# A change to a kernel

A Trainium2 kernel in raw Bass. Each change is traced through the code before it is run; then its result is given, and at the end why.

## The inputs

From the reference program:

~~~python
D_MODEL = 1024
BATCH = 1
SEQ = 512
DEPTH = 1
CTX_LEN = 256
GRID_W = 64
CHUNK = 64
N_DIR = 2
GLA_HEADS = 4
GLA_DK = 64
GLA_DV = 128
GLA_RANK = 16
GLA_TAU = 16.0
GLA_QK = GLA_HEADS * GLA_DK
GLA_V = GLA_HEADS * GLA_DV
GDN_HEADS = 4
GDN_DK = 128
GDN_DV = 128
GDN_QK = GDN_HEADS * GDN_DK
GDN_V = GDN_HEADS * GDN_DV
CONV_K = 3
CONV_CH = 2 * GDN_QK + GDN_V
EPS = 1e-6
SPLIT_SIZES = (GLA_QK, GLA_QK, GLA_V, GLA_V, N_DIR * GLA_RANK,
               GDN_QK, GDN_QK, GDN_V, GDN_V, N_DIR * GDN_HEADS, N_DIR * GDN_HEADS,
               2 * D_MODEL)
D_IN = sum(SPLIT_SIZES)
HG_HEADS = 8
HG_DK = 128
HG_DV = 128
HG_WIDTH = HG_HEADS * HG_DK
MA_INNER = 2 * D_MODEL
MA_HEAD_DIM = 64
MA_HEADS = MA_INNER // MA_HEAD_DIM
MA_GROUPS = 8
MA_STATE = 128
MA_CONV = 5
MA_XB = MA_INNER + MA_GROUPS * MA_STATE
MA_XBC = MA_XB + MA_GROUPS * MA_STATE
PEER_HEADS = 8
PEER_NKEYS = 128
PEER_EXPERTS = PEER_NKEYS * PEER_NKEYS
PEER_TOPK = 16
PEER_DKEY = 256
PEER_BLOCK = 128
def setup_inputs(seed=0):
    out = dict(first_inputs(seed))
    for name, value in second_inputs(seed + 1).items():
        if name != "x":
            out[name + "_2"] = value
    return out
def setup_inputs(seed=0):
    import zlib
    import numpy as np
    out = dict(_drawn_inputs(seed))
    spreads = {}
    factors = {'ctx': 3.447,
     'c_ctx': 4.854,
     'b_mod': 2.982,
     'norm_g': 2.933,
     'gla_ub': 6.459,
     'gla_onorm': 5.283,
     'gdn_onorm': 6.109,
     'b_gate': 5.736}
    for name, (base, spread) in spreads.items():
        noise = np.random.default_rng([zlib.crc32(name.encode()), seed]).standard_normal(out[name].shape)
        drawn = base * np.exp(spread * noise) if base else spread * noise
        out[name] = __import__('jax').numpy.asarray(drawn.astype(out[name].dtype))
    for name, factor in factors.items():
        out[name] = (out[name] * factor).astype(out[name].dtype)
    return out
~~~

## The kernel

This version passes the check below. Parts that the changes do not touch are left out, as marked.

~~~python
import itertools
from contextlib import ExitStack, contextmanager
import concourse.bass as bass
from concourse import mybir
P = 128
D = 1024
KD = D // P
NCTX, NX = 256, 512
T = NCTX + NX
NC = T // P
C0 = NCTX // P
NXC = NX // P
GRID_W = 64
GRID_H = NX // GRID_W
LEVELS = 7
# ... lines 16 to 21 stand in the diff
AX = mybir.AxisListType
GLA_HEADS, GLA_RANK, GLA_TAU = 4, 16, 16.0
GDN_HEADS = 4
HG_HEADS = 8
MA_GROUPS, MA_HPG, MA_P = 8, 4, 64
MA_TAPS = 5
PEER_HEADS, PEER_KEYS, TOPK = 8, 128, 16
ALPHA = 2.0 ** 0.25
ORDER = (tuple(range(NC)), tuple(range(C0 - 1, -1, -1)) + tuple(range(NC - 1, C0 - 1, -1)))
LAST = (P - 1, 0)
class Core:
    def __init__(self, nc, ctx, dram):
        self.nc, self.ctx, self.dram, self.made = nc, ctx, dram, 0
        self.pool = [ctx.enter_context(nc.semaphore(f"stage_signal_{i}")) for i in range(60)]
    def sbuf(self, name, shape, dtype=F32):
        self.made += 1
        return self.nc.sbuf_tensor(f"{name}_{self.made}", shape, dtype)
    def twin(self, ctx, name, shape, dtype, other):
        first = ctx.enter_context(self.sbuf(name, shape, dtype))
        size = 4
        for n in shape[1:]:
            size *= n
        return first, self.nc.alloc_sbuf_tensor_at(f"{name}_twin_{self.made}", shape, other, offset=self.nc.sbuf_base - size)
    @contextmanager
    def stage(self, *names):
        free, given = iter(self.pool), []
        for name in names:
            given.append([next(free) for _ in range(int(name.split("*")[1]))] if "*" in name else next(free))
        with self.nc.Block() as block:
            yield (block, *given)
        sems = [s for g in given for s in (g if isinstance(g, list) else [g])]
        with self.nc.Block() as block:
            @block.sync
            def _(sp):
                for s in sems:
                    sp.sem_clear(s)
def chain(engine, sem):
    count = [0]
    def link(ins):
        count[0] += 1
# ... lines 62 to 73 stand in the diff
            for a in range(4):
                ins = pe.transpose(ps[:, bank, 8 * n + 2 * a:8 * n + 2 * a + 2], flat[0:2, 512 * n + P * a:512 * n + P * a + P],
                                   ident[0:2, 0:2])
        ins.then_inc(cols_turned, 1)
    return turned
def row_products(pe, ps, cond, w, r, rows_done):
    for j in range(KD):
        mm = pe.matmul(ps[:, r, :], cond[:, j, 0:1].to_broadcast([P, P]), w[:, r, 512 * j:512 * j + 512],
                       start=(j == 0), stop=(j == KD - 1))
    mm.then_inc(rows_done, 1)
def norm_turned(core, k, groups, centre, scale, shift, hT, cond, w, rows, b_rows, w_rows=None, opening=None, b_row_load=None, after=(), extra=()):
    nc, ps = core.nc, k.ps
# ... lines 86 to 89 left out
    with ExitStack() as ctx:
        sb = lambda n, s: ctx.enter_context(core.sbuf(n, s, F32))
# ... lines 92 to 94 left out
        flat, e = (sb("nt_flat", [2, 2 * D]), sb("nt_e", [P, 2, KD, 2])) if opening is not None else (None, None)
        with core.stage("cond_in", "ctx_in", "x_in", "w_in*4", "row_in*2", "small_in", "sig_ready", "silu_ready", "eps_ready",
# ... lines 97 to 131 left out
            def _(dve):
# ... lines 133 to 143 left out
                def scaled(g):
                    for t, src in enumerate(groups[g][0]):
                        i = first[g] + t
                        dve.wait_ge(rstd_ready, i + 1)
                        if centre:
                            dve.wait_ge(mean_ready, i + 1)
                            ins = dve.tensor_scalar(xn[:, i, :], src, st[:, 1, i:i + 1], st[:, 3, i:i + 1], ALU.add, ALU.mult)
                        else:
                            ins = dve.tensor_scalar(xn[:, i, :], src, st[:, 3, i:i + 1], None, ALU.mult)
# ... lines 153 to 286 left out
    ps = k.ps
# ... lines 288 to 291 left out
            def _(pe):
                pe.wait_ge(low_ready, 1)
                for b, (t0, nt) in enumerate(tokens):
                    for j in range(KD):
                        c = slice(P * j, P * j + P)
                        mm = product3(pe, ps[:, b, 0:nt], (wh[:, c], wl[:, c]),
                                      (hT[0][:, j, t0:t0 + nt], hT[1][:, j, t0:t0 + nt]), j == 0, j == KD - 1)
                    mm.then_inc(pe_done, 1)
            @block.scalar
            def _(act):
                act.copy(wh[:], w).then_inc(high_ready, 1)
                for n in range(2):
                    act.copy(k.wh[:, n, :], k.w[:, n, :]).then_inc(after_high, 1)
                for b, (t0, nt) in enumerate(tokens):
                    act.wait_ge(pe_done, b + 1)
                    act.copy(dst[:, t0:t0 + nt], ps[0:dst.shape[0], b, 0:nt])
            @block.vector
            def _(dve):
                dve.wait_ge(high_ready, 1)
                dve.tensor_tensor(wl[:], w, wh[:].bitcast(F32), ALU.subtract).then_inc(low_ready, 1)
                for n in range(2):
                    dve.wait_ge(after_high, n + 1)
                    dve.tensor_tensor(k.wl[:, n, :], k.w[:, n, :], k.wh[:, n, :].bitcast(F32), ALU.subtract)
# ... lines 315 to 317 left out
        def _(act):
            for x, bias, out, scratch, silu in jobs:
                kw = {} if bias is None else {"bias": bias}
                act.activation(scratch if silu else out, x, ACT.Sigmoid, **kw).then_inc(sig_ready, 1)
        @block.vector
        def _(dve):
            for n, (x, bias, out, scratch, silu) in enumerate(jobs):
                dve.wait_ge(sig_ready, n + 1)
                if silu:
                    dve.tensor_tensor(out, x, scratch, ALU.mult).then_inc(done, 1)
def gla_pairs(core, k, hT, alrT, gate, f, dec, yT, delta, ready, base, onward):
    nc, d, ps = core.nc, core.dram, k.ps
    H, LV, DEC, E = GLA_HEADS // 2, LEVELS, 2, 2
    RATE = 1.0 / GLA_TAU
    ALL_T, X_T = ((0, 384), (384, 384)), ((NCTX, NX),)
    K, Q, V0, V1, G0, G1 = range(6)
# ... lines 334 to 336 left out
    with ExitStack() as ctx:
        sb = lambda n, s, dt=F32: ctx.enter_context(core.sbuf(n, s, dt))
# ... lines 339 to 350 left out
        S = sb("gla_S", [P, 2, NXC + 1, P])
        scr = sb("gla_scr", [P, E, NX])
        fs = mix[:].rearrange("p a b t -> p (a b t)")[:, 0:2 * T].rearrange("p (a t) -> p a t", a=2)
        tiles = [(d["w_in_gla"][h][ROW[what]], PART[what]) for h in range(H) for what in range(6)]
# ... lines 355 to 357 left out
        after = lambda h, what: first_lot[6 * h + what + 1]
# ... lines 359 to 378 left out
            def _(sp):
                sp.dma_start(ub[:], d["gla_ub"].rearrange("a p b -> p a b")).then_inc(const_in, 16)
                sp.wait_ge(up_clear, 1)
                for dr in range(2):
                    sp.dma_start(up[GLA_RANK * dr:GLA_RANK * dr + GLA_RANK, :, dr, :],
                                 d["gla_up"][:, dr].rearrange("a r c -> r a c")).then_inc(const_in, 16)
                for n, row in enumerate([t[0] for t in tiles] + onward):
                    if n >= 2:
                        sp.wait_ge(low_ready, n - 1)
                    if n >= 2 or not ready:
                        sp.dma_start(w[:, ring_at(n), :], row.rearrange("p k c -> p (k c)")).then_inc(w_in[n % 2], 16)
                    if n == 1:
                        sp.dma_start(restart[:], d["restart"][:, 0, :]).then_inc(mask_in, 16)
                        sp.dma_start(mask[:], d["pair_bits"]).then_inc(mask_in, 16)
            @block.gpsimd
            def _(pool):
                pool.memset(up[:], 0.0).then_inc(up_clear, 1)
                for h in range(H):
                    pool.wait_ge(cum_ready, 2 * h + 2)
                    for lv in range(1, LV + 1):
                        i, size = level_of(h, lv), 1 << (lv - 1)
                        if i > DEC:
                            pool.wait_ge(mix_ready, i - DEC)
                        ke, qe_ = (halved(dec[:, (i - 1) % DEC, a, :], size) for a in range(2))
                        pool.tensor_tensor(ke, crossed(cums[:, h], size, False, True), crossed(cums[:, h], size, False, False), ALU.subtract)
                        pool.tensor_tensor(qe_, crossed(cums[:, h], size, True, False), crossed(cums[:, h], size, True, True),
                                           ALU.subtract).then_inc(diff_ready, 1)
# ... lines 406 to 423 left out
                def fill(count):
                    for _ in range(count):
                        next(ahead, None)
# ... lines 427 to 813 left out
def gdn_heads(core, k, hT, gates, gate, m1, yT, ready, base, onward):
    nc, d, ps = core.nc, core.dram, k.ps
    H, LV, LOTS = GDN_HEADS, LEVELS, 3
    Q, K, V, G = range(4)
    PART = {Q: ((NCTX, NX),), K: ((0, 384), (384, 384)), V: ((0, 384), (384, 384)), G: ((NCTX, NX),)}
    exp_rows = nc.dram_tensor("gdn_exp_rows", (NC, 2, H, P), F32, kind="Internal").ap()
    with ExitStack() as ctx:
        sb = lambda n, s, dt=F32: ctx.enter_context(core.sbuf(n, s, dt))
# ... lines 822 to 834 left out
        TU = sb("gdn_TU", [P, LOTS, 2, 2, 2, P])
# ... lines 836 to 838 left out
        whole = TU[:]
# ... lines 840 to 852 left out
        tiles = [(d["w_in_gdn"][h][what], PART[what]) for h in range(H) for what in (Q, K, V, G)]
# ... lines 854 to 947 left out
                def fill(count):
                    for _ in range(count):
                        next(ahead, None)
# ... lines 951 to 1485 left out
def merge(core, k, hT, w_dram, nA, nB, aT, bT, gate_bias, mixed, odd_or_gates, first_high, after, gate_row, alpha, xs, beside, base, b_dram=None):
    nc = core.nc
    ps = k.ps
    K, GATES, EARLY, LOT, TOP = nA + nB, 2 * KD, 2, 8, NX
# ... lines 1490 to 1710 left out
def norm_rows(core, k, tiles, centre, g, b, scratch, mod=None, beside=(), bounds=None):
    nc, ps = core.nc, k.ps
    NT = len(tiles)
    with ExitStack() as ctx:
        sq, flat = scratch[:, 0:2 * D].rearrange("p (a c) -> p a c", a=2), None if mod is None else scratch[0:2, 2 * D:4 * D]
        st = ctx.enter_context(core.sbuf("nr_st", [P, 4, NT], F32))
        with core.stage("dsteps", "asteps", "sum_ready", "mean_ready", "rstd_ready", "mod_done", "halves_ready", "cols_turned",
# ... lines 1718 to 1721 left out
            def _(sp):
                for dst, src in beside:
                    sp.dma_start(dst, src).then_inc(beside_in, 16)
                if beside:
                    sp.wait_ge(beside_in, 16 * len(beside))
            @block.vector
            def _(dve):
# ... lines 1729 to 1743 left out
                else:
# ... lines 1745 to 1754 left out
                    for i, x in enumerate(tiles):
                        dve.wait_ge(rstd_ready, i + 1)
                        dve.scalar_tensor_tensor(out=x, in0=x, scalar=st[:, 3, i:i + 1], in1=g, op0=ALU.mult, op1=ALU.mult)
                if mod is not None:
                    cols, b_cols = mod[2], mod[3]
                    dve.wait_ge(cols_turned, 1)
# ... lines 1761 to 1764 left out
            def _(act):
                alink = chain(act, asteps)
                act.preload_act_table_set("natural_log_exp_and_others")
                if bounds is not None:
                    act.wait_ge(diff_ready, 1)
                    act.activation(bounds[0][:], bounds[0][:], ACT.Exp).then_inc(bound_ready, 1)
                    act.activation(bounds[3], bounds[3], ACT.Exp).then_inc(bound_ready, 1)
                for i, x in enumerate(tiles):
                    if centre:
                        act.wait_ge(mean_ready, i + 1)
                    kw = {"bias": st[:, 1, i:i + 1]} if centre else {}
                    alink(act.activation(sq[:, i % 2, :], x, ACT.Square, accum_out=st[:, 2, i:i + 1], **kw))
                    alink(act.activation(st[:, 3, i:i + 1], st[:, 2, i:i + 1], ACT.Ln, bias=k.eps[:, 0:1], scale=1.0 / D))
                    act.activation(st[:, 3, i:i + 1], st[:, 3, i:i + 1], ACT.Exp, scale=-0.5).then_inc(rstd_ready, 1)
# ... lines 1779 to 1790 stand in the diff
    d = dram
    with ExitStack() as ctx:
        core = Core(nc, ctx, dram)
        sbt = lambda n, s, dt=F32: ctx.enter_context(core.sbuf(n, s, dt))
        k = Buffers()
        k.ps = ctx.enter_context(nc.psum_tensor("ps", [P, 8, 512], F32))
        k.ident, k.eps = sbt("ident", [P, P]), sbt("eps", [P, 1])
# ... lines 1798 to 1800 left out
        rows = sbt("rows2", [P, 4, 512])
# ... lines 1802 to 1805 left out
                    def _(sp):
                        sp.dma_start(taps[name], ap).then_inc(kept, 16)
                        sp.wait_ge(kept, 16)
        with ExitStack() as mix:
# ... lines 1810 to 1812 left out
            k.ones, k.incl = sbm("ones", [P, P]), sbm("incl", [P, 2, P])
# ... lines 1814 to 1816 left out
            flat = [a[:].rearrange("p k c -> p (k c)") for a in k.ring]
            k.ring_rows = flat[0]
            k.w, k.wh, k.wl = (flat[a > 0][:, 2 * D * a:2 * D * a + 2 * D].rearrange("p (s c) -> p s c", s=2) for a in range(3))
            first_block(core, k, hT, xs, cols, rows, tap)
            if upto > 1:
                mixer_block(core, k, hT, xs, cols, rows, tap)
        if upto > 2:
            k.ring_rows = None
            experts(core, k, xs, cols, rows, out)
def modulation_tiles(homes, w):
    S, slots, loads, at = 512, [], [], 0
    for home in homes:
        n = home.shape[1] // S
        for i in range(0, n, KD):
# ... lines 1831 to 1835 left out
def first_block(core, k, hT, xs, cols2, rows2, tap):
    nc, d = core.nc, core.dram
    with ExitStack() as ctx:
        sbt = lambda n, s, dt=F32: ctx.enter_context(core.sbuf(n, s, dt))
        cols = sbt("cols", [P, 2 * KD, 2])
        rows = sbt("rows", [P, 2, 512])
# ... lines 1842 to 1865 left out
        with ExitStack() as ctx2:
# ... lines 1867 to 1869 left out
            tmp = sbs("gates_tmp", [P, NC, 8])
# ... lines 1871 to 1909 left out
def top16(dve, link, values, copy, best, index):
# ... lines 1911 to 1914 left out
    each(lambda n: dve.max(best[n][:, 0:8], values[n]))
    each(lambda n: dve.max_index(index[n][:, 0:8], best[n][:, 0:8], values[n]))
# ... lines 1917 to 1924 stand in the diff
ND = P * DENSE
N_DG = ND // TG
# ... lines 1927 to 1938 left out
def route_heads(core, k, x, iota16, chosenT, h_dram, listed, w):
    nc, d, ps = core.nc, core.dram, k.ps
    H, W, R, BANKS = PEER_HEADS, 4, 3, 4
    x_rows, rows_at, rows_gate = listed
    with ExitStack() as ctx:
        sb = lambda n, s, dt=F32: ctx.enter_context(core.sbuf(n, s, dt))
# ... lines 1945 to 1948 left out
        copy, copy2 = sb("pr_copy", [P, 2, NXC, P]), sb("pr_copy2", [P, NXC, 2 * P])
# ... lines 1950 to 1957 left out
        chosen = sb("chosen", [P, NXC, 3, P])
        s1 = sb("pr_s1", [P, NXC, H])
        order = [("q", 0, 0), ("q", 0, 1)]
# ... lines 1961 to 1968 left out
        with core.stage(f"w_in*{W}", "keys_in", "high_ready", "low_ready", "tile_done", "tile_read", "h_ready", "h_stored*3",
# ... lines 1970 to 1994 left out
            def _(pool):
                for n in range(len(order)):
                    pool.wait_ge(high_ready, n + 1)
                    pool.tensor_tensor(wl[:, n % R, :], w[:, n % W, :], wh[:, n % R, :].bitcast(F32),
                                       ALU.subtract).then_inc(low_ready, 1)
# ... lines 2000 to 2042 left out
            def _(act):
# ... lines 2044 to 2070 left out
                for n in range(R):
                    high(n)
# ... lines 2073 to 2086 stand in the diff
            @block.vector
            def _(dve):
                link = chain(dve, dsteps)
                big = [P, NXC, TOPK, TOPK]
                for h in range(H):
# ... lines 2092 to 2104 left out
                    ins = dve.tensor_tensor(chosen[:, :, 2, at], top[:], top[:, :, 0:1].to_broadcast([P, NXC, TOPK]), ALU.subtract)
                    if h == H - 1:
                        ins.then_inc(shift_ready, 1)
# ... lines 2108 to 2122 left out
def spread_gates(core, k, x, chosenT, iota, g_dram, h_dram, w):
    nc, d, ps = core.nc, core.dram, k.ps
# ... lines 2125 to 2127 left out
    with ExitStack() as ctx:
        sb = lambda n, s, dt=F32: ctx.enter_context(core.sbuf(n, s, dt))
        wh, wl = sb("sg_wh", [P, R, KD * P], F32R), sb("sg_wl", [P, R, KD * P], F32R)
        hb = sb("sg_hb", [P, 3, ND])
        one, two = sb("sg_one", [P, OH, P]), sb("sg_two", [P, OH, P])
# ... lines 2133 to 2135 left out
        with core.stage(f"w_in*{W}", "high_ready", "low_ready", "tile_done", "tile_read", "h_ready", "h_stored*3",
# ... lines 2137 to 2165 left out
            def _(dve):
# ... lines 2167 to 2171 left out
                for n in range(quads):
# ... lines 2173 to 2177 left out
                    for a in range(4):
                        t = 4 * n + a
                        ins = dve.tensor_scalar(two[:, t0 + a, :], iota, chosenT[:, 1, t:t + 1], chosenT[:, 2, t:t + 1],
# ... lines 2181 to 2188 left out
            def _(pe):
                ahead = stream(pe, ps, x, wh, wl, R, [ND] * count, low_ready, tile_done, tile_read, BANKS)
                for n in range(quads):
                    pe.wait_ge(hot_ready, n + 1)
                    if n >= 5:
                        pe.wait_ge(g_read, n - 4)
                    for a in range(4):
                        t = (4 * n + a) % OH
                        mm = pe.matmul(ps[:, 3 + n % 5, P * a:P * a + P], one[:, t, :], two[:, t, :], start=True, stop=True)
                    mm.then_inc(g_done, 1)
                    for _ in range(steps_to(n + 1) - steps_to(n)):
                        next(ahead, None)
                for _ in ahead:
                    pass
# ... lines 2203 to 2236 left out
def expert_sums(core, k, x, g_dram, h_dram, listed, acc, xs, gate_row, out):
    nc, d, ps = core.nc, core.dram, k.ps
    M, E, R, UV = N_JG * JG, EARLY_GROUPS * JG, 3, 5
    x_rows, rows_at, rows_gate = listed
    L = M - E - 4
# ... lines 2242 to 2244 left out
        sb = lambda n, s, dt=F32: ctx.enter_context(core.sbuf(n, s, dt))
# ... lines 2246 to 2293 left out
            def _(pool):
                for n in range(P):
                    if n >= UV:
                        pool.wait_ge(row_added, n - UV + 1)
                    pool.indirect_dma_start(uv[:, n % UV, :], None, d["peer_uv"],
                                            bass.IndirectOffsetOnAxis(ap=rows_at[:, n:n + 1], axis=0)).then_inc(uv_in[n % UV], 16)
# ... lines 2300 to 2485 left out
    dims = [ap.ap[0], [2 * size, NX // (2 * size)], [apart, 2]]
# ... lines 2487 to 2489 left out
def gated_heads(core, k, hT, lower, norm_w, oT, dt, loga, par, ready, base, onward):
    nc, d, ps = core.nc, core.dram, k.ps
    H, LV, DEC = HG_HEADS, LEVELS, 2
    PART = (((0, 384), (384, 384)), ((NCTX, NX),))
    with ExitStack() as ctx:
        sb = lambda n, s, dt=F32: ctx.enter_context(core.sbuf(n, s, dt))
# ... lines 2496 to 2508 left out
        S = sb("hg_S", [P, 2, NXC + 1, P])
# ... lines 2510 to 2514 left out
        tiles = [(d["w_in_hg"][h][row], PART[one], dst)
                 for h in range(H)
                 for row, one, dst in ((0, 0, f[:, 0, :]), (1, 0, f[:, 1, :]), (3, 1, q[:, h % 2, :]), (2, 0, v[:]), (4, 1, gate[:]))]
        tiles.append((d["w_in_dt"][0], PART[0], dT))
        FF, FB, Q, V, G = range(5)
# ... lines 2520 to 2532 left out
        with core.stage("w_in*2", "const_in", "high_ready", "low_ready", "lot_done", "evicted", "sig_ready", "f_ready",
# ... lines 2534 to 2543 left out
            def _(sp):
                for n, row in enumerate([t[0] for t in tiles] + onward):
                    if n >= 2:
                        sp.wait_ge(low_ready, n - 1)
                    if n >= 2 or not ready:
                        sp.dma_start(w[:, ring_at(n), :], row.rearrange("p k c -> p (k c)")).then_inc(w_in[n % 2], 16)
                    if n == 1:
                        sp.dma_start(restart[:], d["restart"][:, 0, :]).then_inc(const_in, 16)
                        sp.dma_start(mask[:], d["pair_bits"]).then_inc(const_in, 16)
            @block.gpsimd
            def _(pool):
                def diff(h, lv):
                    i, size = level_of(h, lv), 1 << (lv - 1)
                    if i > DEC:
                        pool.wait_ge(mix_ready, i - DEC)
                    ke, qe_ = (halved(dec[:, (i - 1) % DEC, a, :], size) for a in range(2))
                    pool.tensor_tensor(ke, crossed(cums[:, h % 2], size, False, True), crossed(cums[:, h % 2], size, False, False), ALU.subtract)
                    pool.tensor_tensor(qe_, crossed(cums[:, h % 2], size, True, False), crossed(cums[:, h % 2], size, True, True),
                                       ALU.subtract).then_inc(diff_ready, 1)
                for h in range(H):
                    pool.wait_ge(cum_ready, 2 * h + 2)
                    for lv in range(1, LV + 1):
                        diff(h, lv)
# ... lines 2567 to 2584 left out
                def fill(count):
                    for _ in range(count):
                        next(ahead, None)
# ... lines 2588 to 2807 left out
            def _(dve):
# ... lines 2809 to 2866 left out
                def states(h, dr):
# ... lines 2868 to 2871 left out
                    for i, c in enumerate(ORDER[dr][1:-1], 1):
                        nxt = slot if i < C0 else slot + 1
                        ins = dve.scalar_tensor_tensor(out=S[:, dr, nxt, :], in0=S[:, dr, slot, :], scalar=ebl[:, h % 2, dr, c:c + 1],
# ... lines 2875 to 2955 left out
def ssd_groups(core, k, hT, dt, loga, yz_dram, ready, base, onward):
    nc, d, ps = core.nc, core.dram, k.ps
    G, J = MA_GROUPS, MA_HPG
    PART = (((0, 384), (384, 384)), ((NCTX, NX),))
    with ExitStack() as ctx:
        sb = lambda n, s, dt_=F32: ctx.enter_context(core.sbuf(n, s, dt_))
# ... lines 2962 to 2966 left out
        cw, cb = sb("ma_cw", [P, G, 4, MA_TAPS]), sb("ma_cb", [P, G, 4])
        par = sb("ma_par", [P, G, 2, 2])
        xtok, btok = sb("ma_xtok", [P, NC, 2 * P]), sb("ma_btok", [P, NC, P])
        xdt, xw = sb("ma_xdt", [P, 2, NXC, 2 * P]), sb("ma_xw", [P, NC, 2 * P])
        lcs, exs = sb("ma_lc", [P, 2, 2, NC, J]), sb("ma_ex", [P, 2, 2, NC, J])
        nlc, wf = sb("ma_nlc", [P, 2, NC, J]), sb("ma_wf", [P, 2, NC, J])
        cbm = sb("ma_cbm", [P, 2, NXC, P])
        L, ce = sb("ma_L", [P, 2, J, P]), sb("ma_ce", [P, 2, J, P])
# ... lines 2975 to 2980 stand in the diff
                 for row, dst in ((X0, raw[:, 0, :]), (X1, raw[:, 1, :]), (B, raw[:, 0, :]), (C, raw[:, 1, NCTX:T]),
                                  (Z0, z[:, g % 2, 0, :]), (Z1, z[:, g % 2, 1, :]))]
# ... lines 2983 to 2987 left out
        over = lambda a, n=NC: a.unsqueeze(3).to_broadcast([P, n, J, MA_P])
        by_col = lambda a: a.rearrange("p (r w) -> p w r", w=GRID_W)
# ... lines 2990 to 3001 stand in the diff
            @block.sync
            def _(sp):
                def out(g):
                    sp.wait_ge(out_ready, g + 1)
                    sp.dma_start(yz_dram[g], z[:, g % 2]).then_inc(stored, 16)
                sp.dma_start(cw[:], d["ma_conv_w"].rearrange("g p a t -> p g a t")).then_inc(const_in, 16)
                sp.dma_start(cb[:], d["ma_conv_b"].rearrange("g p a -> p g a")).then_inc(const_in, 16)
                sp.dma_start(par[:], d["ma_par"].rearrange("g p a b -> p g a b")).then_inc(const_in, 16)
                for n, row in enumerate([t[0] for t in tiles] + onward):
                    if n >= 2:
                        sp.wait_ge(low_ready, n - 1)
                    if n >= 2 or not ready:
                        sp.dma_start(w[:, ring_at(n), :], row.rearrange("p k c -> p (k c)")).then_inc(w_in[n % 2], 16)
                    if n % 6 == 4 and n > 12:
                        out(n // 6 - 2)
                out(G - 2)
                out(G - 1)
                sp.wait_ge(stored, 16 * G)
            @block.gpsimd
            def _(pool):
                def timed(g, dr):
                    if dr == 0:
                        pool.wait_ge(t_copied, 6 * g + 4)
                    if g > 0:
                        pool.wait_ge(y_done, 2 * NXC * (g - 1) + NXC * (dr + 1))
                    pool.tensor_tensor(heads(xdt[:, dr]), heads(xtok[:, C0:NC]),
                                       over(dt[:, C0:NC, dr, J * g:J * g + J], NXC), ALU.mult).then_inc(xdt_ready, 1)
                for g in range(G):
                    timed(g, 0)
                    for s in range(2 * NXC):
                        i, c = 2 * NXC * g + s, s % NXC
                        if s == 1:
                            timed(g, 1)
                        pool.wait_ge(ce_ready, i + 1)
                        if s == 0:
                            pool.wait_ge(x_ready, 4 * g + 4)
                        pool.tensor_tensor(ce[:, i % 2], ce[:, i % 2],
                                           cT[:, P * c:P * c + P].unsqueeze(1).to_broadcast([P, J, P]), ALU.mult).then_inc(ce_scaled, 1)
            @block.tensor
            def _(pe):
# ... lines 3042 to 3057 left out
                def fill(count):
                    for _ in range(count):
                        next(ahead, None)
                def turned(g, src, half):
                    n = 6 * g + 2 * src + half
                    pe.wait_ge(x_ready, 4 * g + src + 1)
                    if n >= 2:
                        pe.wait_ge(t_copied, n - 1)
# ... lines 3066 to 3068 left out
                    for c in ((0, 1, 2, 3), (4, 5))[half]:
                        mm = pe.transpose(ps[:, half, P * (c % 4):P * (c % 4) + P], a[:, P * c:P * c + P], k.ident[:])
                    mm.then_inc(t_done, 1)
                def sums(g):
                    if g > 0:
                        pe.wait_ge(abs_ready, 2 * NXC * g)
                    for dr in range(2):
# ... lines 3076 to 3092 stand in the diff
                    n, c = 10 * g + 5 * dr + i, ORDER[dr][i]
                    if i == 0:
                        pe.wait_ge(xw_ready, 2 * g + dr + 1)
                        pe.wait_ge(t_copied, 6 * g + 6)
# ... lines 3097 to 3099 left out
                def norm(g):
                    pe.wait_ge(sq_ready, g + 1)
                    for e in range(2):
                        mm = pe.matmul(ps[:, 2, :], k.ones[:], y[:, e, :], start=(e == 0), stop=(e == 1))
# ... lines 3104 to 3109 left out
                for g in range(G):
# ... lines 3111 to 3113 left out
                    pe.wait_ge(x_ready, 4 * g + 4)
                    if g > 1:
                        pe.wait_ge(rstd_ready, g - 1)
# ... lines 3117 to 3119 left out
                    mm.then_inc(cb_done, 1)
                    rows_of(g, 0)
                    fill(3)
                    for i in range(NC - 1):
                        added(g, 0, i)
                        fill(1)
                    if g > 0:
                        pe.wait_ge(cbm_ready, g + 1)
# ... lines 3128 to 3136 stand in the diff
                                fill(1)
                        if c == 0:
# ... lines 3139 to 3144 left out
                        slot = ORDER[dr][C0:].index(C0 + c)
                        for j in range(J):
                            o = ps[MA_P * (j % 2):MA_P * (j % 2) + MA_P, 4 + j // 2, P * c:P * c + P]
                            hs = slice(MA_P * j, MA_P * j + MA_P)
# ... lines 3149 to 3155 stand in the diff
                        for src in range(2):
                            for half in range(2):
                                turned(g + 1, src, half)
                        fill(4)
                norm(G - 1)
            @block.scalar
            def _(act):
# ... lines 3163 to 3182 left out
                def opened(g, j):
# ... lines 3184 to 3190 left out
                    if j == B:
                        if g > 0:
                            act.wait_ge(t_done, 6 * g)
                            act.wait_ge(cb_done, g)
# ... lines 3195 to 3200 left out
                    act.activation(cols(to[:, NCTX:T]), by_col(cv[:, j % 2, NCTX:T]), ACT.Silu).then_inc(x_ready, 1)
# ... lines 3202 to 3204 left out
                def copied(g, src):
                    to = xtok[:, :, P * src:P * src + P] if src < 2 else btok[:]
                    for half, (c0, c1) in enumerate(((0, 4), (4, 6))):
                        act.wait_ge(t_done, 6 * g + 2 * src + half + 1)
# ... lines 3209 to 3213 left out
                        act.copy(to[:, c0:c1, :], ps[:, half, 0:P * (c1 - c0)].rearrange("p (c t) -> p c t", c=c1 - c0)).then_inc(t_copied, 1)
                def ends(g):
                    act.wait_ge(lc_ready, g + 1)
                    act.activation(exs[:, :, 1], lcs[:, :, 1], ACT.Exp)
                    act.activation(exs[:, :, 0], exs[:, :, 0], ACT.Exp).then_inc(ex_ready, 1)
                def exponents(g, s):
                    i, dr, c = 2 * NXC * g + s, s // NXC, s % NXC
# ... lines 3221 to 3229 stand in the diff
                    act.activation(L[:, i % 2], L[:, i % 2], ACT.Exp, scale=-1.0).then_inc(l_ready, 1)
                def squares(g):
                    act.wait_ge(zy_ready, g + 1)
                    act.activation(y[:], z[:, g % 2], ACT.Square).then_inc(sq_ready, 1)
                def rstd(g):
# ... lines 3235 to 3238 left out
                    act.activation(rs[:], rs[:], ACT.Exp, scale=-0.5).then_inc(rstd_ready, 1)
# ... lines 3240 to 3314 left out
            def _(dve):
                link = chain(dve, steps)
                mid = MA_TAPS // 2
                def low(n):
# ... lines 3319 to 3321 left out
                    elif n < len(tiles) + len(onward):
                        dve.wait_ge(high_ready, n + 1)
                        dve.tensor_tensor(wl[:, ring_at(n), :], w[:, ring_at(n), :], wh[:, ring_at(n), :].bitcast(F32),
                                          ALU.subtract).then_inc(low_ready, 1)
                def conv(g, j, parts=(0, 1)):
                    dve.wait_ge(evicted, lots_to(g, j) - (1 if parts == (0,) else 0))
                    if 4 * g + j >= 2:
                        dve.wait_ge(x_ready, 4 * g + j - 1)
                    r, o = raw[:, j % 2, :], cv[:, j % 2, :]
                    spans = (((0, NCTX, 1),) if j < C else ()) + ((NCTX, NX, GRID_W),)
                    for at, (lo, n, step) in enumerate(spans):
# ... lines 3333 to 3336 left out
                        for s in (-2, -1, 1, 2):
                            o0, o1 = max(0, -s * step), n - max(0, s * step)
                            ins = dve.scalar_tensor_tensor(out=dst[:, o0:o1], in0=src[:, o0 + s * step:o1 + s * step],
                                                           scalar=cw[:, g, j, mid + s:mid + s + 1], in1=dst[:, o0:o1],
                                                           op0=ALU.mult, op1=ALU.add)
                            if s == 2 and at + 1 == len(spans):
                                ins.then_inc(conv_done, 1)
                            else:
                                link(ins)
                def sums(g):
                    dve.wait_ge(sums_done, g + 1)
# ... lines 3348 to 3353 stand in the diff
                                      ALU.mult).then_inc(wf_ready, 1)
                    dve.wait_ge(wf_ready, g + 1)
                def weighted(g, dr):
                    if dr == 0:
                        dve.wait_ge(t_copied, 6 * g + 4)
# ... lines 3359 to 3361 left out
                def masked(g):
                    dve.wait_ge(cb_done, g + 1)
                    for dr in range(2):
                        ins = dve.tensor_tensor(cbm[:, dr], ps[:, 2, :].rearrange("p (c t) -> p c t", c=NXC),
                                                k.incl[:, dr, :].unsqueeze(1).to_broadcast([P, NXC, P]), ALU.mult)
                    ins.then_inc(cbm_ready, 1)
                    dve.wait_ge(cbm_ready, g + 1)
                def states(g, dr):
                    slot = 0
                    for i, c in enumerate(ORDER[dr][:-1]):
# ... lines 3372 to 3378 left out
                        if i > 0:
                            dve.tensor_tensor(S[:, dr, nxt, :], tmp[:], ps[:, n % 2, 0:2 * P], ALU.add).then_inc(u_read, 1)
# ... lines 3381 to 3397 left out
                def multiplied(g):
                    dve.wait_ge(y_read, 2 * g + 2)
                    rm = lambda a: a.rearrange("p (r w) -> p r w", w=GRID_W)
                    for e in range(2):
                        ins = dve.tensor_tensor(rm(z[:, g % 2, e, :]), y[:, e, :].rearrange("p (w r) -> p r w", r=GRID_H),
                                                rm(z[:, g % 2, e, :]), ALU.mult)
                    ins.then_inc(zy_ready, 1)
                def normed(g):
                    dve.wait_ge(rstd_ready, g + 1)
                    for e in range(2):
# ... lines 3408 to 3415 stand in the diff
                conv(0, X0)
                low(3)
# ... lines 3418 to 3422 left out
                for g in range(G):
                    last, n = g + 1 == G, 6 * g + 6
# ... lines 3425 to 3434 left out
                    for s in range(1, 2 * NXC):
# ... lines 3436 to 3447 left out
                            conv(g + 1, B, (s - 5,))
                        if not last and s == 7:
# ... lines 3450 to 3455 stand in the diff
                normed(G - 1)
def mixer_block(core, k, hT, xs, cols, rows, tap):
    nc, d = core.nc, core.dram
    with ExitStack() as ctx:
        sbt = lambda n, s, dt=F32: ctx.enter_context(core.sbuf(n, s, dt))
        xt = [xs[:, t, :] for t in range(NXC)]
        with ExitStack() as ctx2:
            sb2 = lambda n, s, dt=F32: ctx2.enter_context(core.sbuf(n, s, dt))
            oT, o_low = core.twin(ctx2, "oT", [P, HG_HEADS, NX], F32, F32R)
            yz_dram = nc.dram_tensor("yz_by_group", (MA_GROUPS, P, 2, NX), F32, kind="Internal").ap()
            with ExitStack() as ctx3:
                sb3 = lambda n, s: ctx3.enter_context(core.sbuf(n, s))
                dt, loga = (rows[:, 2 + a, 0:64 * NC].rearrange("p (c a h) -> p c a h", c=NC, a=2) for a in range(2))
# ... lines 3469 to 3556 left out
    rows_of = lambda w: w.reshape(-1, P, w.shape[-1])
# ... lines 3558 to 3602 left out
~~~

## The check

Each version is built for the chip and then run in the instruction-level simulator with its race detector on. The run must end, and the outputs must be finite and agree with the reference within bounds. A version can fail by a data race, a semaphore race, a deadlock, NaN or inf, wrong values, a read of memory that it has not written, or a refusal by the build. The simulator fills memory that was never written with NaN and refuses most reads of bytes that still belong to an earlier tile.

## Change 1, to the kernel above

~~~diff
--- before.py
+++ after.py
@@ -16,6 +16,7 @@
 EPS = 1e-6
 F32 = mybir.dt.float32
 F32R = mybir.dt.float32r
+BF16 = mybir.dt.bfloat16
 U32 = mybir.dt.uint32
 ALU = mybir.AluOpType
 ACT = mybir.ActivationFunctionType
@@ -62,12 +63,18 @@
         ins.then_inc(sem, 1)
         engine.wait_ge(sem, count[0])
     return link
-def modulated_products(pe, ps, cond, tiles, tile_in, mod_done, halves_ready, cols_turned, ident, flat, bank):
-    for n, rows in enumerate(tiles):
-        tile_in(n)
+def modulated_products(pe, ps, cond, tiles, tile_in, mod_done, halves_ready, cols_turned, ident, flat, bank, beside=False):
+    if beside:
         for j in range(KD):
-            mm = pe.matmul(ps[0:2, 4 + n, :], cond[:, j, :], rows[j], start=(j == 0), stop=(j == KD - 1))
-        mm.then_inc(mod_done, 1)
+            for n, rows in enumerate(tiles):
+                mm = pe.matmul(ps[32 * n:32 * n + 2, 4 + n, :], cond[:, j, :], rows[j], start=(j == 0), stop=(j == KD - 1))
+        mm.then_inc(mod_done, len(tiles))
+    else:
+        for n, rows in enumerate(tiles):
+            tile_in(n)
+            for j in range(KD):
+                mm = pe.matmul(ps[0:2, 4 + n, :], cond[:, j, :], rows[j], start=(j == 0), stop=(j == KD - 1))
+            mm.then_inc(mod_done, 1)
     def turned():
         for n in range(len(tiles)):
             pe.wait_ge(halves_ready, n + 1)
@@ -1779,12 +1786,12 @@
                 if mod is not None:
                     for n in range(4):
                         act.wait_ge(mod_done, n + 1)
-                        act.copy(flat[0:2, 512 * n:512 * n + 512], ps[0:2, 4 + n, :]).then_inc(halves_ready, 1)
+                        act.copy(flat[0:2, 512 * n:512 * n + 512], ps[32 * n:32 * n + 2, 4 + n, :]).then_inc(halves_ready, 1)
             @block.tensor
             def _(pe):
                 if mod is not None:
                     modulated_products(pe, ps, mod[0], mod[1], lambda n: None, mod_done, halves_ready, cols_turned,
-                                       k.ident, flat, 3)()
+                                       k.ident, flat, 3, True)()
 class Buffers:
     pass
 def program(nc, dram, out, taps=None, upto=99):
@@ -1917,8 +1924,8 @@
     each(lambda n: dve.match_replace(copy[n], best[n][:, 0:8], values[n], -3.0e38))
     each(lambda n: dve.max(best[n][:, 8:16], copy[n]))
     each(lambda n: dve.max_index(index[n][:, 8:16], best[n][:, 8:16], copy[n]))
-EARLY_GROUPS = 15
-ROUTE_SHARES = (4, 4, 5, 4, 5, 4, 5, 7)
+EARLY_GROUPS = 16
+ROUTE_SHARES = (4, 4, 5, 4, 5, 4, 5, 11)
 ROUTE_TILES = sum(ROUTE_SHARES)
 BEHIND = 4
 DENSE = 3
@@ -2073,14 +2080,16 @@
                 act.wait_ge(rows_turned, 1)
                 act.copy(x_rows[:].rearrange("p (h c) -> p h c", h=2), ps[:, 6:8, :]).then_inc(rows_kept, 1)
                 for n in range(len(order)):
+                    if n == len(order) - 1:
+                        act.preload_act_table_set("exp_and_others")
+                        act.wait_ge(shift_ready, 1)
+                        act.activation(chosen[:, :, 2, :], chosen[:, :, 2, :], ACT.Exp).then_inc(exp_ready, 1)
+                        act.preload_act_table_set("gelu_and_others")
                     evict(n)
                     high(n + R)
                     for h in range(H):
                         if n == (2 if h == 0 else q_at[h, 1] + 1):
                             scored(h)
-                act.preload_act_table_set("exp_and_others")
-                act.wait_ge(shift_ready, 1)
-                act.activation(chosen[:, :, 2, :], chosen[:, :, 2, :], ACT.Exp).then_inc(exp_ready, 1)
                 for a in range(3):
                     act.wait_ge(turned, a + 1)
                     act.copy(chosenT[:, a, :], ps[:, 4 + a, 0:ND]).then_inc(turn_read, 1)
@@ -2975,6 +2984,7 @@
         S = sb("ma_H", [P, 2, NXC + 1, 2 * P])
         tmp = sb("ma_tmp", [P, 2 * P])
         rs = sb("ma_rs", [P, NX])
+        cum, sel = sb("ma_cum", [P, 2, P], BF16), sb("ma_sel", [P, 32], BF16)
         X0, X1, B, C, Z0, Z1 = range(6)
         tiles = [(d["w_in_ma"][g][row], PART[row > B], dst)
                  for g in range(G)
@@ -2990,12 +3000,12 @@
         cols = lambda a: a.rearrange("p (w r) -> p w r", r=GRID_H)
         SLOT = (8, 8, 8, 7, 6, 5, 3, 3)
         with core.stage("w_in*2", "const_in", "high_ready", "low_ready", "lot_done", "evicted", "conv_done",
-                        "x_ready", "t_done", "t_copied", "cb_done", "cbm_ready", "sums_done", "lc_ready", "ex_ready",
+                        "x_ready", "t_done", "t_copied", "cb_done", "cbm_ready", "sums_done", "lc_ready", "cum_ready", "ex_ready",
                         "wf_ready", "xw_ready", "xdt_ready", "u_done", "u_read", "rows_done", "ce_ready", "abs_ready", "l_ready", "m_ready",
                         "ce_scaled", "y_done", "y_read", "zs_ready", "zy_ready", "sq_ready", "ss_done", "rstd_ready", "out_ready",
                         "stored", "steps", "asteps") as (
                 block, w_in, const_in, high_ready, low_ready, lot_done, evicted, conv_done,
-                x_ready, t_done, t_copied, cb_done, cbm_ready, sums_done, lc_ready, ex_ready,
+                x_ready, t_done, t_copied, cb_done, cbm_ready, sums_done, lc_ready, cum_ready, ex_ready,
                 wf_ready, xw_ready, xdt_ready, u_done, u_read, rows_done, ce_ready, abs_ready, l_ready, m_ready,
                 ce_scaled, y_done, y_read, zs_ready, zy_ready, sq_ready, ss_done, rstd_ready, out_ready,
                 stored, steps, asteps):
@@ -3076,17 +3086,24 @@
                         a = loga[:, :, dr, J * g:J * g + J]
                         o = ps[:, 3, 48 * dr:48 * dr + 48].rearrange("p (a c h) -> p a c h", a=2, c=NC)
                         pe.matmul(o[:, 0], k.incl[:, dr, :], a, start=True, stop=True)
-                        mm = pe.matmul(o[:, 1], k.ones[:], a, start=True, stop=True)
+                        pe.matmul(o[:, 1], k.ones[:], a, start=True, stop=True)
+                    for n in range(4):
+                        mm = pe.matmul(ps[32 * n:32 * n + 32, 3, P:3 * P], loga[:, C0:NC, :, J * g:J * g + J], k.incl[:],
+                                       start=True, stop=True)
                     mm.then_inc(sums_done, 1)
                 def rows_of(g, s):
                     i, dr, c = 2 * NXC * g + s, s // NXC, s % NXC
                     if s == 0:
-                        pe.wait_ge(lc_ready, g + 1)
+                        pe.wait_ge(cum_ready, g + 1)
+                    elif s == 1:
+                        pe.wait_ge(cbm_ready, g + 1)
+                        if g > 0:
+                            pe.wait_ge(rstd_ready, g)
                     else:
-                        pe.wait_ge(abs_ready, i)
+                        pe.wait_ge(abs_ready, i - 1)
                     for j in range(J):
-                        mm = pe.matmul(ps[:, 3, P * j:P * j + P],
-                                       loga[:, C0 + c, dr, J * g + j:J * g + j + 1].to_broadcast([P, P]), k.incl[:, dr, :],
+                        m = 2 * J * c + J * dr + j
+                        mm = pe.matmul(ps[:, 3 - s % 2, P * j:P * j + P], sel[:, m:m + 1].to_broadcast([P, P]), cum[:, dr, :],
                                        start=True, stop=True)
                     mm.then_inc(rows_done, 1)
                 def added(g, dr, i):
@@ -3128,9 +3145,12 @@
                         norm(g - 1)
                     for s in range(2 * NXC):
                         i, dr, c = 2 * NXC * g + s, s // NXC, s % NXC
-                        if s + 1 < 2 * NXC:
-                            rows_of(g, s + 1)
-                        fill(SLOT[s] // 2)
+                        if s == 0:
+                            fill(SLOT[s] // 2)
+                            rows_of(g, 1)
+                            fill(SLOT[s] - SLOT[s] // 2)
+                        else:
+                            fill(SLOT[s] - (0, 0, 2, 3, 0, 0, 0, 0)[s])
                         if s in (2, 3):
                             for a in ((0, 1), (2, 3, 4))[s - 2]:
                                 added(g, 1, a)
@@ -3149,7 +3169,8 @@
                             pe.matmul(o, xdt[:, dr, c, hs], L[:, i % 2, j, :], start=(s == 0), stop=False)
                             mm = pe.matmul(o, S[:, dr, slot, hs], ce[:, i % 2, j, :], start=False, stop=(s == 2 * NXC - 1))
                         mm.then_inc(y_done, 1)
-                        fill(SLOT[s] - SLOT[s] // 2 - (0, 0, 2, 3, 0, 0, 0, 0)[s])
+                        if s + 2 < 2 * NXC:
+                            rows_of(g, s + 2)
                     if g + 1 < G:
                         sums(g + 1)
                         fill(4)
@@ -3221,9 +3242,10 @@
                     act.wait_ge(rows_done, i + 1)
                     if i >= 2:
                         act.wait_ge(y_done, i - 1)
-                    act.activation(ce[:, i % 2], ps[:, 3, :].rearrange("p (h t) -> p h t", h=J), ACT.Exp).then_inc(ce_ready, 1)
+                    bank = ps[:, 3 - s % 2, :]
+                    act.activation(ce[:, i % 2], bank.rearrange("p (h t) -> p h t", h=J), ACT.Exp).then_inc(ce_ready, 1)
                     for j in range(J):
-                        ins = act.activation(L[:, i % 2, j, :], ps[:, 3, P * j:P * j + P], ACT.Abs,
+                        ins = act.activation(L[:, i % 2, j, :], bank[:, P * j:P * j + P], ACT.Abs,
                                              bias=nlc[:, dr, C0 + c, j:j + 1])
                     ins.then_inc(abs_ready, 1)
                     act.wait_ge(abs_ready, i + 1)
@@ -3348,6 +3370,14 @@
                     link(dve.tensor_copy(lcs[:], ps[:, 3, 0:96].rearrange("p (d a c h) -> p d a c h", d=2, a=2, c=NC)))
                     dve.tensor_scalar(nlc[:], lcs[:, :, 0], -1.0, None, ALU.mult)
                     dve.tensor_tensor(exs[:, :, 0], lcs[:, :, 1], lcs[:, :, 0], ALU.subtract).then_inc(lc_ready, 1)
+                def split(g):
+                    if g > 0:
+                        dve.wait_ge(rows_done, 2 * NXC * g)
+                    whole, rest = ps[:, 3, P:3 * P].rearrange("p (d t) -> p d t", d=2), tmp[:].rearrange("p (d t) -> p d t", d=2)
+                    link(dve.tensor_copy(cum[:], whole))
+                    link(dve.tensor_tensor(rest[64:128], whole[64:128], cum[64:128], ALU.subtract))
+                    link(dve.tensor_copy(cum[64:128], rest[64:128]))
+                    dve.tensor_tensor(cum[96:128], rest[96:128], cum[96:128], ALU.subtract).then_inc(cum_ready, 1)
                 def weights(g):
                     dve.wait_ge(ex_ready, g + 1)
                     dve.tensor_tensor(wf[:], exs[:, :, 0], dt[:, :, :, J * g:J * g + J].rearrange("p c d h -> p d c h"),
@@ -3408,8 +3438,11 @@
                         ins = dve.scalar_tensor_tensor(out=z[:, g % 2, e, :], in0=z[:, g % 2, e, :], scalar=par[:, g, e, 1:2], in1=rs[:],
                                                        op0=ALU.mult, op1=ALU.mult)
                     ins.then_inc(out_ready, 1)
+                link(dve.tensor_tensor(sel[:], k.ident[:, 0:32], k.ident[:, 64:96], ALU.add))
+                link(dve.tensor_tensor(sel[:], sel[:], k.ident[:, 96:128], ALU.add))
                 dve.wait_ge(const_in, 48)
                 sums(0)
+                split(0)
                 weights(0)
                 for n in range(3):
                     low(n)
@@ -3450,6 +3483,7 @@
                             conv(g + 1, C)
                     if not last:
                         sums(g + 1)
+                        split(g + 1)
                         weights(g + 1)
                 skipped(G - 1)
                 multiplied(G - 1)
~~~

### Trace

1. Hunks in order.
   - `BF16` is defined.
   - `modulated_products` gains `beside`: four products go to `ps[32n:32n+2, 4+n, :]`, interleaved over j, with one `mod_done` increment of 4. `norm_rows` passes True and copies from partitions 32n.
   - `EARLY_GROUPS` goes 15 to 16 and the last route share 7 to 11.
   - The ACT queue of `route_heads` moves its Exp before the last `evict`, with two table preloads.
   - `ssd_groups` gains `cum` [P,2,P] and `sel` [P,32] in BF16 and semaphore `cum_ready`.
   - `sums` adds four matmuls into bank 3, columns 128:384.
   - `rows_of` uses `sel` and `cum`, alternating banks 3 and 2.
   - The step loop moves `rows_of` and `fill`; `exponents` reads the alternating bank.
   - DVE gains `split` and the building of `sel`.

2. `beside`. Outputs start at partitions 0, 32, 64, 96 in banks 4 to 7, which are legal column tile positions. Can the interleaved groups clear each other's written bits? Each `start` clears one bank on one quadrant, and all four pairs differ. The removed `tile_in(n)` was `lambda n: None` at this call, so no wait is lost. The single increment sits on the matmul j=7, n=3; matmuls complete in program order, so it covers all four, and ACT's waits 1 to 4 are met together. An increment of 4 on an engine semaphore differs from the usual 1; the Trainium skill does not say that a larger one is refused. `act.copy` reads partitions 32n, 32n+1 and writes `flat[0:2, ...]`, so `turned` finds its data where it did before.

3. Constants. Shares sum 4+4+5+4+5+4+5+11 = 42, up from 38, a growth of 4. `E = EARLY_GROUPS * JG` grows by `JG`, whose value is not printed. With JG = 4 the two growths match and the remainder for the next stage stays 64-42 = 22 = 60-38. A growth of 4 also leaves any position in the W = 4 ring unchanged. Whether JG is 4 rests on an omitted line.

4. Moved Exp. Could ACT wait on `shift_ready` before head 7 is scored? `scored(7)` runs at n = q_at[7,1]+1. With eleven trailing tiles that would precede n = len(order)-1, though the code building `order` is omitted. DVE then works through head 7 and on the way increments `shift_ready`. No printed DVE line needs the last `evict`. The exp set is loaded before Exp and the gelu set restored before the last tile; the later work shown is copies, which every set contains.

5. Columns of `sums`. The stationary operand `loga[:, C0:NC, :, J*g:J*g+J]` is 4·2·4 = 32 columns ordered c, dr, j. `k.incl[:]` gives 256 moving columns, so each output is 32 x 256 fp32 = 1 KiB per partition inside bank 3. Columns 128:384 do not touch 0:96. All these groups are single-matmul `start=True, stop=True`, so cleared bits harm nothing. In `rows_of`, `m = 2*J*c + J*dr + j` = 8c+4dr+j, ranging 0 to 31, which agrees with the column order. An exact shape check of a two-dimensional output against a three-dimensional moving operand is not visible.

6. Arithmetic of `split`. `cum` first holds the bf16 rounding on all 128 partitions. Partitions 64:128 then get the rounded residue, and 96:128 get residue minus that. So 0:32 is high, 64:96 middle, 96:128 low; 32:64 is an unused copy. `sel` column m has ones at partitions m, 64+m and 96+m, because it adds `ident` columns 0:32, 64:96 and 96:128. The product is high+middle+low, about 24 bits, broadcast to every output partition. Accuracy is preserved, and the second index of `cum[:, dr, :]` picks the direction.

7. Same-engine hazards in `split`. The copy, the subtract and the second copy each go through `link`, which waits; the last op signals `cum_ready`. Each op has at most one PSUM input, and the final one has both SBUF inputs starting at 96. `tmp` is scratch also used by DVE's `states`, whose printed read is on DVE; no printed Pool or PE line touches it. `sel` is written and linked before `split(0)`, so `cum_ready` ≥ 1 covers it.

8. Bank 3. PE now waits `cum_ready` instead of `lc_ready` at s=0. Does the read of columns 0:96 stay covered? `link(dve.tensor_copy(lcs[:], ...))` finishes before `split` begins, so yes. Rewriting by `sums(g)` waits `abs_ready` 8g, after all exponent reads of the old group. `split(g)` waits `rows_done` 8g before overwriting `cum`; for g=1 that is 8, every row product of group 0.

9. Bank 2 was shared by the `cb` product and `norm`. For g=0, `rows_of(0,1)` waits `cbm_ready` 1, closing against `masked(0)`. For g=3 it waits `cbm_ready` 4 and `rstd_ready` 3, so norm(2) has been read by ACT. The next `cb` follows `sums(g+1)`, whose `abs_ready` 8(g+1) covers the odd-step reads. The final `norm(G-1)` waits `sq_ready` 8, and PE's y at s=7 already depends on L of that step, after its Abs.

10. Counts. s=2, g=0: i=2, wait `abs_ready` ≥ 1, the Abs of s=0, which used bank 3 as s=2 does. s=3 waits 2. Last, g=7, s=7: i=63, wait 62, the Abs of s=5. ACT reads `ps[:, 3 - s % 2, :]` after `rows_done` i+1, matching bank for bank.

11. Deadlock question. At step s the rows of s+1 are already issued at the end of s-1, so ACT can reach exponents(s+1), which need only y of s-1. That is as far as it reached in the old order when the second half of the fills ran, so moving those fills ahead of y(s) withdraws nothing from ACT. Fill totals per step are unchanged: step 3 gives 7-3 = 4 both ways. Step 0 puts fill(4) before `rows_of(g,1)`, and that call also needs rstd(g-1). The old loop put norm before `rows_of(g,1)`, so squares(g-1) must precede exponents(g,1) on ACT. The place of `rstd` there is omitted, so no cycle can be shown.

12. Budget. The stage takes 39 of 60 semaphores; `cum` and `sel` add 576 bytes per partition, a small growth.

13. Nothing printed breaks. The riskiest new access is the odd rows in bank 2, closed by `pe.wait_ge(cbm_ready, g + 1)`, `pe.wait_ge(rstd_ready, g)` and the `abs_ready` wait in `sums`. Remaining doubt lies in ACT's omitted order and the builder's shape checks. The forecast is that the version will pass.

Verdict before the run: it passes the check (chance of passing: 76 in 100).

### Result

The version was refused by the build.

~~~text
AssertionError: matmul: the stationary operand (lhsT) lowers to [[2048, 128], [32, 8], [1, 4]], which must be a [K, M] pattern with exactly one free dimension (got 3 dims including the partition dim); slice or rearrange lhsT so its free dims merge (the compiler back end: "RHS AP can only have one free dimension")
  line 3506, in mixer_block: ssd_groups(core, k, hT, dt, loga, yz_dram, 2, 1,
  line 3050, in ssd_groups: @block.tensor
  line 3122, in _: sums(0)
  line 3091, in sums: mm = pe.matmul(ps[32 * n:32 * n + 32, 3, P:3 * P], loga[:, C0:NC, :, J * g:J * g + J], k.incl[:],
~~~

## Trying a fix

The message refuses the stationary operand of the four products that the change adds to PE's `sums`: `loga[:, C0:NC, :, J * g:J * g + J]`. In `rows`, one partition steps 2048 elements. Chunk and direction merge, since a direction steps 32 and a chunk 64, giving `[32, 8]`; the four heads of a group give `[1, 4]`. Only 4 of each 32 are taken, so the two dims cannot merge, and no slice holds all 32 columns in one dim. One product per head has one free dim, but its 8 rows would start off the column tiles. So the repair must supply a packed copy. A [P, 32] tile does, filled by DVE: group 0 first, then the next group once `sums_done` frees it. The printed `rows_of` operands have one free dim already.

~~~diff
--- before.py
+++ after.py
@@ -2986,4 +2986,5 @@
         rs = sb("ma_rs", [P, NX])
         cum, sel = sb("ma_cum", [P, 2, P], BF16), sb("ma_sel", [P, 32], BF16)
+        packed = sb("ma_packed", [P, 32])
         X0, X1, B, C, Z0, Z1 = range(6)
         tiles = [(d["w_in_ma"][g][row], PART[row > B], dst)
@@ -3001,10 +3002,10 @@
         SLOT = (8, 8, 8, 7, 6, 5, 3, 3)
         with core.stage("w_in*2", "const_in", "high_ready", "low_ready", "lot_done", "evicted", "conv_done",
-                        "x_ready", "t_done", "t_copied", "cb_done", "cbm_ready", "sums_done", "lc_ready", "cum_ready", "ex_ready",
+                        "x_ready", "t_done", "t_copied", "cb_done", "cbm_ready", "sums_done", "lc_ready", "cum_ready", "packed_ready", "ex_ready",
                         "wf_ready", "xw_ready", "xdt_ready", "u_done", "u_read", "rows_done", "ce_ready", "abs_ready", "l_ready", "m_ready",
                         "ce_scaled", "y_done", "y_read", "zs_ready", "zy_ready", "sq_ready", "ss_done", "rstd_ready", "out_ready",
                         "stored", "steps", "asteps") as (
                 block, w_in, const_in, high_ready, low_ready, lot_done, evicted, conv_done,
-                x_ready, t_done, t_copied, cb_done, cbm_ready, sums_done, lc_ready, cum_ready, ex_ready,
+                x_ready, t_done, t_copied, cb_done, cbm_ready, sums_done, lc_ready, cum_ready, packed_ready, ex_ready,
                 wf_ready, xw_ready, xdt_ready, u_done, u_read, rows_done, ce_ready, abs_ready, l_ready, m_ready,
                 ce_scaled, y_done, y_read, zs_ready, zy_ready, sq_ready, ss_done, rstd_ready, out_ready,
@@ -3088,6 +3089,7 @@
                         pe.matmul(o[:, 0], k.incl[:, dr, :], a, start=True, stop=True)
                         pe.matmul(o[:, 1], k.ones[:], a, start=True, stop=True)
+                    pe.wait_ge(packed_ready, g + 1)
                     for n in range(4):
-                        mm = pe.matmul(ps[32 * n:32 * n + 32, 3, P:3 * P], loga[:, C0:NC, :, J * g:J * g + J], k.incl[:],
+                        mm = pe.matmul(ps[32 * n:32 * n + 32, 3, P:3 * P], packed[:], k.incl[:].rearrange("p d t -> p (d t)"),
                                        start=True, stop=True)
                     mm.then_inc(sums_done, 1)
@@ -3371,4 +3373,7 @@
                     dve.tensor_scalar(nlc[:], lcs[:, :, 0], -1.0, None, ALU.mult)
                     dve.tensor_tensor(exs[:, :, 0], lcs[:, :, 1], lcs[:, :, 0], ALU.subtract).then_inc(lc_ready, 1)
+                def pack(g):
+                    dve.tensor_copy(packed[:].rearrange("p (c d h) -> p c d h", c=NXC, d=2),
+                                    loga[:, C0:NC, :, J * g:J * g + J]).then_inc(packed_ready, 1)
                 def split(g):
                     if g > 0:
@@ -3379,4 +3384,6 @@
                     link(dve.tensor_copy(cum[64:128], rest[64:128]))
                     dve.tensor_tensor(cum[96:128], rest[96:128], cum[96:128], ALU.subtract).then_inc(cum_ready, 1)
+                    if g + 1 < G:
+                        pack(g + 1)
                 def weights(g):
                     dve.wait_ge(ex_ready, g + 1)
@@ -3439,4 +3446,5 @@
                                                        op0=ALU.mult, op1=ALU.mult)
                     ins.then_inc(out_ready, 1)
+                pack(0)
                 link(dve.tensor_tensor(sel[:], k.ident[:, 0:32], k.ident[:, 64:96], ALU.add))
                 link(dve.tensor_tensor(sel[:], sel[:], k.ident[:, 96:128], ALU.add))
~~~

The stationary operand becomes 32 adjacent columns in the order chunk, direction, head, so `m` in `rows_of` still fits. PE waits for `packed_ready` g + 1; DVE refills only after `sums_done` g + 1, and that refill stands before the rest of group g, so no cycle arises. The cost is 128 bytes per partition and a 40th of 60 semaphores. A tight space total, or a second fault behind the refusal in bank 2 or the unseen ACT order, remains the risk. Chance of passing: 73 in 100.

The patched version passed the check.

The run confirms that a packed stationary operand cures the refusal and that the rest of the change passes; it was not run on a chip. The run does not prove that flattening `k.incl[:]` was needed. The try's "must supply a packed copy" is too strong: the run shows that a packed copy suffices, not that no other repair exists. The patch gives up 128 bytes per partition, and PE's `sums` now waits for DVE. "its 8 rows would start off the column tiles" holds for heads 1 to 3; head 0 would start on one.

## Why change 1 failed

The rule that decides the case comes from the builder's message: a plain matmul's stationary operand must lower to exactly one free dimension, counted after the free dims that can merge have merged. Before the change the printed products kept to it. `sums` had `k.incl[:, dr, :]` or `k.ones[:]` stationary and the gapped `loga` slice moving, and `rows_of` broadcast a single `loga` column. `sums(0)` breaks the rule while the PE queue is built.

On a chip. The build refuses this version, so no program exists and nothing reaches a chip.

The trace in hindsight. Step 5 counted the columns of the stationary operand and their order, but did not work out their steps. It then doubted only the two-dimensional output against the three-dimensional moving operand, while the refused operand was the stationary one.

Two printed lines pointed to it. The layout in `mixer_block` keeps 32 heads per direction, so a slice of 4 leaves gaps. The neighbouring products pass `a = loga[:, :, dr, J * g:J * g + J]` as the moving operand. Among the printed products of `loga`, the change was the first to make a gapped slice stationary.

Step 13's "Nothing printed breaks" was therefore false, and its riskiest access, the odd rows in bank 2, was not where the build stopped. The recounts of 42 shares, 39 semaphores and 576 bytes hold. The patched version leaves step 2's increment of `len(tiles)` and the waits on banks 2 and 3 as the change wrote them, and it passed the check. The patch does not settle step 5's own doubt at these products, since it also flattened the moving operand.

To carry over. When a change makes a sliced view the stationary operand of a matmul, write out its steps and counts from the underlying layout and check that the free dims merge into one; a slice that served as the moving operand is no evidence.
